# A change to a kernel

A Trainium2 kernel in raw Bass for eight cores. Each change is traced through the code before it is run; then its result is given, and at the end why.

## The inputs

From the reference program:

~~~python
D_MODEL = 4096
BATCH = 1
SEQ = 256
DEPTH = 2
CHUNK = 64
N_META = 16
EPS = 1e-6
NEG_INF = -1e30
A_HEADS = 32
A_KV_HEADS = 4
HEAD_DIM = 64
A_WIDTH = A_HEADS * HEAD_DIM
KV_WIDTH = A_KV_HEADS * HEAD_DIM
WINDOW = 128
WINDOW_CHUNKS = WINDOW // CHUNK
POOL_WINDOWS = (2, 4, 8, 16)
B_GROUPS = len(POOL_WINDOWS)
B_WIDTH = D_MODEL - A_WIDTH
B_GROUP_WIDTH = B_WIDTH // B_GROUPS
C_WIDTH = D_MODEL
CONV_WIDTH = 31
REL_BUCKETS = 32
REL_MAX_DIST = 128
N_EVEN = (DEPTH + 1) // 2
N_ODD = DEPTH // 2
AB_IN = A_WIDTH + 2 * KV_WIDTH + A_WIDTH + B_WIDTH + B_WIDTH
AB_SPLITS = (A_WIDTH, A_WIDTH + KV_WIDTH, A_WIDTH + 2 * KV_WIDTH,
             2 * A_WIDTH + 2 * KV_WIDTH, 2 * A_WIDTH + 2 * KV_WIDTH + B_WIDTH)
C_IN = 3 * C_WIDTH
kernel_name = "hybrid_swa_pool_conformer_trunk"
_drawn_inputs = setup_inputs
def setup_inputs(seed: int = 0) -> dict:
    key = jax.random.key(seed)
    ks = jax.random.split(key, 20)
    f32 = jnp.float32
    nrm = lambda k, shape, s: jax.random.normal(k, shape, f32) * s
    return {
        "x": nrm(ks[0], (BATCH, SEQ, D_MODEL), 1.0),
        "meta_tokens": nrm(ks[1], (N_META, D_MODEL), 1.0),
        "norm_g": 1.0 + nrm(ks[2], (DEPTH, D_MODEL), 0.02),
        "final_norm_g": 1.0 + nrm(ks[3], (D_MODEL,), 0.02),
        "rel_bias": nrm(ks[4], (REL_BUCKETS, A_HEADS), 0.5),
        "w_in_ab": nrm(ks[5], (N_EVEN, D_MODEL, AB_IN), D_MODEL ** -0.5),
        "attn_sinks": nrm(ks[6], (N_EVEN, A_HEADS), 0.5),
        "w_pool": nrm(ks[7], (N_EVEN, B_GROUPS, B_GROUP_WIDTH, B_GROUP_WIDTH), B_GROUP_WIDTH ** -0.5),
        "pool_scale": 1.0 + nrm(ks[8], (N_EVEN, B_WIDTH), 0.05),
        "w_out_ab": nrm(ks[9], (N_EVEN, A_WIDTH + B_WIDTH, D_MODEL), (A_WIDTH + B_WIDTH) ** -0.5),
        "w_in_c": nrm(ks[10], (N_ODD, D_MODEL, C_IN), D_MODEL ** -0.5),
        "dw_w": nrm(ks[11], (N_ODD, CONV_WIDTH, C_WIDTH), CONV_WIDTH ** -0.5),
        "dw_b": nrm(ks[12], (N_ODD, C_WIDTH), 0.02),
        "ln_g": 1.0 + nrm(ks[13], (N_ODD, C_WIDTH), 0.02),
        "ln_b": nrm(ks[14], (N_ODD, C_WIDTH), 0.02),
        "w_out_c": nrm(ks[15], (N_ODD, C_WIDTH, D_MODEL), C_WIDTH ** -0.5),
    }
def setup_inputs(seed=0):
    import zlib
    import numpy as np
    out = dict(_drawn_inputs(seed))
    spreads = {}
    factors = {'norm_g': 3.877,
     'final_norm_g': 8.048,
     'attn_sinks': 64.0,
     'pool_scale': 3.112,
     'dw_b': 4.754,
     'ln_g': 38.569,
     'ln_b': 37.122}
    for name, (base, spread) in spreads.items():
        noise = np.random.default_rng([zlib.crc32(name.encode()), seed]).standard_normal(out[name].shape)
        drawn = base * np.exp(spread * noise) if base else spread * noise
        out[name] = __import__('jax').numpy.asarray(drawn.astype(out[name].dtype))
    for name, factor in factors.items():
        out[name] = (out[name] * factor).astype(out[name].dtype)
    return out
~~~

## The kernel

This version passes the check below. Parts that the changes do not touch are left out, as marked.

~~~python
from contextlib import ExitStack
import math
import numpy as np
import concourse.bass as bass
from concourse import mybir
F32 = mybir.dt.float32
ALU = mybir.AluOpType
ACT = mybir.ActivationFunctionType
AX = mybir.AxisListType
P = 128
D = 4096
KB = D // P
META, SEQ, CHUNK = 16, 256, 64
HEADS, KV, HD = 32, 4, 64
SCALE = HD ** -0.5
TAPS = 31
POOL_W = (2, 4, 8, 16)
EPS = 1e-6
NEG = -1e30
CORES = 8
WORKERS = CORES // 2
NEW = SEQ // WORKERS
HOLD = 55
TG = 32
GROUPS = 3
OWN = GROUPS * TG
LEAD = 16
BAND = 3 * CHUNK
KEYS = BAND + META
OWN_AT = BAND - OWN
HN0 = OWN_AT - LEAD
HN = LEAD + OWN
SUMS = KEYS + GROUPS + 2
ROUNDS = 2 * GROUPS
HEADS_R = 4
RING = 10
ROW = 2
CH = 2048
STRIP = 512
STRIPS = CH // STRIP
UNITS = {"q": (1, 32), "kv": (1, 8), "ga": (1, 32), "gb": (1, 32), "u": (1, 32), "pool": (1, 4), "out0": (2, 32),
         "val": (2, 32), "gate": (2, 32), "gc": (2, 32), "out1": (2, 32)}
STAGES = (("q", 0), ("kv", 0), ("ga", 0), ("gb", 0), ("u", 0), ("out0", 0), ("out0", 1), ("val", 0), ("gate", 0),
          ("val", 1), ("gate", 1), ("gc", 0), ("gc", 1), ("out1", 0), ("out1", 1))
NCH = {name: n for name, (_, n) in UNITS.items()}
CHUNKS = sum(k * n for k, n in UNITS.values())
POOL_AFTER = ("out0", 0, 7)
COLS = {}
NCOL = 0
# ... lines 50 to 53 left out
EARLY = COLS["mask"]
MATS = ("ident", "same")
def streamed():
    order = []
    for name, k in STAGES:
        for j in range(NCH[name]):
            order.append((name, k, j))
            if (name, k, j) == POOL_AFTER:
                order.extend(("pool", 0, i) for i in range(NCH["pool"]))
    return order
PLACE = {chunk: c for c, chunk in enumerate(streamed())}
def place(name, k, j):
    return PLACE[name, k, j]
def end(name, k):
    return place(name, k, NCH[name] - 1) + 1
def transfers():
    out, c = [], 0
    while c < CHUNKS:
        n = 1 if c < 2 or c >= CHUNKS - 2 else ROW
        out.append((c, n))
        c += n
    return out
LANDED = {}
# ... lines 77 to 80 left out
def build(nc, works_in, wstream, xt, cols_in, bias_in, rows_in, mats_in, gf_in, out):
    with ExitStack() as ctx:
        def sb(name, shape):
            return ctx.enter_context(nc.sbuf_tensor(name, shape, F32))
        def sem(name):
            return ctx.enter_context(nc.semaphore(name))
        raw = sb("raw", [P, RING, CH])
        cols = sb("cols", [P, NCOL])
        mats = sb("mats", [P, len(MATS), P])
# ... lines 90 to 96 left out
        root1 = sb("root1", [P, 3, GROUPS])
# ... lines 98 to 105 left out
        def carver(store, size):
            at = 0
            def carve(n, start=None):
                nonlocal at
                at = (at if start is None else start) + n
                assert at <= size
                return store[:, at - n:at]
            return carve
        work = carver(sb("work", [P, 4 * KB * OWN]), 4 * KB * OWN)
# ... lines 115 to 121 left out
        d = work(GROUPS * STRIP).rearrange("p (g c) -> p g c", g=GROUPS)
        dT = work(GROUPS * STRIP).rearrange("p (g b c) -> p g b c", g=GROUPS, b=4)
        prod = work(2 * NEW * TAPS, 4 * 2 * STRIP).rearrange("p (k t s) -> p k t s", k=2, t=NEW)
        vv = work(GROUPS * STRIP).rearrange("p (g c) -> p g c", g=GROUPS)
        sg = work(GROUPS * STRIP).rearrange("p (g c) -> p g c", g=GROUPS)
        junk = work(STRIP)
        o = work(4 * STRIP, 4 * 2 * STRIP + 2 * NEW * TAPS).rearrange("p (n g c) -> p n g c", n=2, g=2)
        attn = carver(sb("attn", [P, 13696]), 13696)
# ... lines 130 to 141 left out
        pb = attn(4 * HN).rearrange("p (k t) -> p k t", k=4)
        yT = attn(KB * OWN, 0).rearrange("p (k t) -> p k t", k=KB)
        yb = attn(GROUPS * STRIP).rearrange("p (g c) -> p g c", g=GROUPS)
        uT = attn(2 * KB // 2 * OWN, 0).rearrange("p (n k t) -> p n k t", n=2, k=KB // 2)
        y = attn(KB * NEW).rearrange("p (k t) -> p k t", k=KB)
        sqc = attn(KB * NEW).rearrange("p (k t) -> p k t", k=KB)
        sgc = attn(2 * STRIP).rearrange("p (g c) -> p g c", g=2)
        ycT = attn(KB * NEW).rearrange("p (k t) -> p k t", k=KB)
        ps = ctx.enter_context(nc.psum_tensor("ps", [P, 8, STRIP], F32))
        def col(name, i=0, n=1):
            return cols[:, COLS[name] + i:COLS[name] + i + n]
        def mat(name):
            return mats[:, MATS.index(name), :]
        def blocks(name, k0, n, t):
            return col(name, k0, n).unsqueeze(2).broadcast_to([P, n, t])
        raw_full = [sem(f"raw_full{s}") for s in range(RING)]
        chunks_used = sem("chunks_used")
# ... lines 159 to 202 left out
        h_ready = sem("h_ready")
        h_squared = sem("h_squared")
        h_turned = sem("h_turned")
        h1T_ready = sem("h1T_ready")
        rms1_mm = sem("rms1_summed")
        rms1_out = sem("rms1_added")
        rstd1_ready = sem("rstd1_ready")
        val_out = sem("glu_value_ready")
        sig_done = sem("glu_sigmoid_ready")
        u_ready = sem("glu_ready")
        u_turned = sem("glu_turned")
        uT_ready = sem("glu_t_ready")
        conv_done = sem("conv_done")
        ln_mean_mm = sem("ln_mean_summed")
        centred = sem("ln_centred")
        ln_squared = sem("ln_squared")
        ln_var_mm = sem("ln_var_summed")
        ln_scaled = sem("ln_scaled")
        ln_silu = sem("ln_silu_ready")
        gate_c = sem("gate_c_ready")
        c_turned = sem("gate_c_turned")
        cT_ready = sem("gate_c_t_ready")
# ... lines 225 to 231 left out
        dve_step = sem("dve_step")
# ... lines 233 to 235 left out
        def _(sp):
            with sp.If(sp.value_load(works_in, min_val=0, max_val=1) == 1):
                def x_load(g):
                    sp.dma_start(xT[:, 4 * g:4 * g + 4, :], xt[:, 4 * g:4 * g + 4, :]).then_inc(x_loaded[g], 16)
                x_load(0)
                for i, (c, n) in enumerate(transfers()):
                    if c + n > RING:
                        sp.wait_ge(chunks_used, c + n - RING)
                    sp.dma_start(raw[:, c % RING:c % RING + n, :].rearrange("p n w -> p (n w)"),
                                 wstream[:, c:c + n, :].rearrange("p n w -> p (n w)")).then_inc(raw_full[c % RING], 16)
# ... lines 246 to 255 left out
        def _(pool):
            with pool.If(pool.value_load(works_in, min_val=0, max_val=1) == 1):
                nc.gpsimd.memset(ones[:, :], 1.0).then_inc(ones_set, 1)
                nc.gpsimd.memset(zero[:, :], 0.0).then_inc(ones_set, 1)
                nc.gpsimd.memset(sq_all[:, KEYS:], 1.0).then_inc(ones_set, 1)
                pool.wait_ge(bias_in_s, 16)
                pool.wait_ge(cols_in_s, 16)
                for g in range(GROUPS):
                    rows = bias[:, 8 * g:8 * g + 8, :]
                    nc.gpsimd.tensor_tensor(rows, rows,
                                            col("mask", KEYS * g, KEYS).unsqueeze(1).broadcast_to([P, 8, KEYS]),
                                            ALU.add).then_inc(bias_ready, 1)
        @block.tensor
        def _(pe):
            with pe.If(pe.value_load(works_in, min_val=0, max_val=1) == 1):
                def landed(c):
                    slot, count = LANDED[c]
                    pe.wait_ge(raw_full[slot], count)
                def unit(name, k, bank, stationary, groups, free=(), hooks=(), ready=(), onto=None):
                    hooks, ready = dict(hooks), dict(ready)
                    for j in range(NCH[name]):
                        for task in hooks.get(j, ()):
                            task()
                        if j == 0:
                            for s, n in free:
                                pe.wait_ge(s, n)
                            if onto is not None:
                                for i, g in enumerate(groups):
                                    nc.tensor.matmul(ps[:, bank + i, :], mat("ident"), onto(g), start=True, stop=False)
                        if j in ready:
                            pe.wait_ge(*ready[j])
                        c = place(name, k, j)
                        landed(c)
                        for i, g in enumerate(groups):
                            for s in range(STRIPS):
                                mm = nc.tensor.matmul(ps[TG * s:TG * s + TG, bank + i, :], stationary(j, s, g),
                                                      raw[:, c % RING, STRIP * s:STRIP * s + STRIP],
                                                      start=j == 0 and onto is None, stop=j == NCH[name] - 1)
                        mm.then_inc(chunks_used, 1)
                def own_x(kb, s, g):
                    return xT[:, kb, OWN_AT + TG * g:OWN_AT + TG * g + TG]
                def own(kb, s, g):
                    return hown[:, kb, LEAD + TG * g:LEAD + TG * g + TG]
# ... lines 299 to 313 left out
                    def nothing(bank, first):
                        return nc.tensor.matmul(ps[:, bank, :], ones[:, :], zero[:, :].broadcast_to([P, STRIP]),
                                                start=first, stop=not first)
# ... lines 317 to 336 left out
                def turn(bank, src, done, *waits):
                    def task():
                        for s, n in waits:
                            pe.wait_ge(s, n)
                        for b in range(4):
                            tr = nc.tensor.transpose(ps[:, bank, P * b:P * b + P], src[:, P * b:P * b + P],
                                                     mat("ident"))
                        tr.then_inc(done, 1)
                    return task
                def scores(r):
                    def task():
                        if r:
                            pe.wait_ge(ya_out, r)
                        else:
                            pe.wait_ge(qT_ready, GROUPS)
                        for par in range(2):
                            rows = slice(64 * par, 64 * par + 64)
                            for b in range(2):
                                for s in range(STRIPS):
                                    mm = nc.tensor.matmul(ps[TG * s:TG * s + TG, 6 + par, KEYS * b:KEYS * b + KEYS],
                                                          qT[rows, r // 2, 2 * (r % 2) + b, TG * s:TG * s + TG],
                                                          kT[rows, s, :], start=True, stop=True)
                        mm.then_inc(s_done, 1)
                    return task
                def probs_turn(r):
                    def task():
                        pe.wait_ge(exp_done, r + 1)
                        for e in range(HEADS_R):
                            nc.tensor.transpose(ps[:, 6, P * e:P * e + P], lg[:, e, 0:P], mat("ident"))
                            tr = nc.tensor.transpose(ps[0:KEYS - P, 7, P * e:P * e + P], lg[:, e, P:KEYS],
                                                     mat("ident"))
                        tr.then_inc(p_turned, 1)
                    return task
                def weighted_values(r):
                    def task():
                        pe.wait_ge(pt_ready, r + 1)
                        for e in range(HEADS_R):
                            par, b = e // 2, e % 2
                            for s in range(STRIPS):
                                out_ = ps[TG * s:TG * s + TG, 6, HD * (2 * b + par):HD * (2 * b + par) + HD]
                                lhs = slice(P * e + TG * s, P * e + TG * s + TG)
                                kv = slice(HD * s, HD * s + HD)
                                nc.tensor.matmul(out_, pt[:, 0, lhs], v[:, 0, kv], start=True, stop=False)
                                mm = nc.tensor.matmul(out_, pt[0:KEYS - P, 1, lhs], v[0:KEYS - P, 1, kv],
                                                      start=False, stop=True)
                        mm.then_inc(pv_done, 1)
                    return task
                def pool_products():
                    pe.wait_ge(dT_ready, GROUPS)
                    for j in range(NCH["pool"]):
                        c = place("pool", 0, j)
                        landed(c)
                        for g in range(GROUPS):
                            for s in range(STRIPS):
                                mm = nc.tensor.matmul(ps[TG * s:TG * s + TG, 3 + g, :], dT[:, g, j, TG * s:TG * s + TG],
                                                      raw[:, c % RING, STRIP * s:STRIP * s + STRIP],
                                                      start=j == 0, stop=j == NCH["pool"] - 1)
                        mm.then_inc(chunks_used, 1)
                def hidden_sums():
                    pe.wait_ge(h_squared, 2 * GROUPS)
                    pe.wait_ge(h1T_ready, 5)
                    for n in range(2):
                        mm = nc.tensor.matmul(ps[:, 6, 0:GROUPS], mat("same"), ssq[:, n, :], start=n == 0, stop=n == 1)
                    mm.then_inc(rms1_mm, 1)
                def channel_sums(src, bank, done, *waits):
                    def task():
                        for s, n in waits:
                            pe.wait_ge(s, n)
                        for kb in range(KB):
                            mm = nc.tensor.matmul(ps[:, bank, 0:NEW], ones[:, :], src[:, kb, :],
                                                  start=kb == 0, stop=kb == KB - 1)
                        mm.then_inc(done, 1)
                    return task
# ... lines 410 to 412 left out
                keys_values()
                pe.wait_ge(mats_in_s, 16)
                unit("ga", 0, 3, own, every, ready={0: (hn_ready, 4)}, hooks={
                    2: [turn(6, q[:, 0, :], q_turned, (q_copied, 1), (kT_ready, 1))],
# ... lines 417 to 439 left out
                unit("out0", 1, 3, lambda kb, s, g: yT[:, kb, TG * g:TG * g + TG], every, free=((yb_ready, 3),), hooks={
                    3: [turn(6, h[:, 0, 0, :], h_turned, (h_ready, 1), (ybT_ready, 2))],
                    4: [turn(7, h[:, 1, 0, :], h_turned, (h_ready, 2), (ybT_ready, 3))],
                    6: [turn(6, h[:, 2, 0, :], h_turned, (h_ready, 3), (h1T_ready, 1))]})
                def h1(kb, s, g):
                    return h1T[:, kb, TG * g:TG * g + TG]
                unit("val", 0, 0, h1, every, free=((h_ready, 3),), ready={0: (h1T_ready, 3), 16: (h1T_ready, 6)}, hooks={
                    3: [turn(7, h[:, 0, 1, :], h_turned, (h_ready, 4), (h1T_ready, 2))],
                    4: [turn(6, h[:, 1, 1, :], h_turned, (h_ready, 5), (h1T_ready, 3))],
                    6: [turn(7, h[:, 2, 1, :], h_turned, (h_ready, 6), (h1T_ready, 4))],
                    12: [hidden_sums]})
                unit("gate", 0, 3, h1, every, free=((h_ready, 6),))
                unit("val", 1, 0, h1, every, free=((val_out, 3),), hooks={
                    4: [turn(7, sg[:, 0, :], u_turned, (u_ready, 1), (h1T_ready, 6))],
                    6: [turn(6, sg[:, 1, :], u_turned, (u_ready, 2), (rms1_out, 1))],
                    8: [turn(7, sg[:, 2, :], u_turned, (u_ready, 3), (uT_ready, 1))]})
                unit("gate", 1, 3, h1, every, free=((sig_done, 3),))
                unit("gc", 0, 0, h1, every[1:], free=((val_out, 6),), hooks={
                    3: [turn(6, sg[:, 0, :], u_turned, (u_ready, 4), (uT_ready, 2))],
                    4: [turn(7, sg[:, 1, :], u_turned, (u_ready, 5), (uT_ready, 3))],
                    6: [turn(6, sg[:, 2, :], u_turned, (u_ready, 6), (uT_ready, 4))]})
                unit("gc", 1, 3, h1, every[1:], free=((sig_done, 6),), hooks={
                    3: [turn(7, sgc[:, 0, :], c_turned, (gate_c, 1), (uT_ready, 5))],
                    4: [turn(6, sgc[:, 1, :], c_turned, (gate_c, 2), (uT_ready, 6))],
                    9: [channel_sums(y, 7, ln_mean_mm, (conv_done, 2), (cT_ready, 1))],
                    16: [channel_sums(sqc, 6, ln_var_mm, (ln_squared, 1), (cT_ready, 2))]})
                def yc(kb, s, g):
                    return ycT[:, kb, TG * (g - 1):TG * g]
                unit("out1", 0, 0, yc, every[1:], free=((gate_c, 2),), onto=lambda g: h[:, g, 0, :],
                     ready={0: (yc_ready, 1), 16: (yc_ready, 2)}, hooks={
                    2: [turn(7, sgc[:, 0, :], c_turned, (gate_c, 3), (centred, 1))],
                    3: [turn(6, sgc[:, 1, :], c_turned, (gate_c, 4), (var_ready, 3))]})
                def first_sums():
                    pe.wait_ge(h2_squared, 2)
                    pe.wait_ge(cT_ready, 3)
                    nc.tensor.matmul(ps[:, 7, 0:2], mat("same"), ss2[:, 0, :], start=True, stop=False)
                unit("out1", 1, 3, yc, every[1:], free=((gate_c, 4),), onto=lambda g: h[:, g, 1, :],
                     hooks={6: [first_sums]})
                pe.wait_ge(h2_squared, 4)
                nc.tensor.matmul(ps[:, 7, 0:2], mat("same"), ss2[:, 1, :], start=False, stop=True).then_inc(rms2_mm, 1)
        @block.vector
        def _(dve):
            works = dve.value_load(works_in, min_val=0, max_val=1)
            with dve.If(works == 0):
                idle = raw[0:1, :, :]
                nc.vector.memset(idle, 0.0).then_inc(held, 1)
                for i in range(HOLD):
                    dve.wait_ge(held, i + 1)
                    nc.vector.tensor_tensor(idle, idle, idle, ALU.mult).then_inc(held, 1)
                dve.wait_ge(held, HOLD + 1)
            with dve.If(works == 1):
                steps = 0
                def after(ins):
                    nonlocal steps
                    steps += 1
                    ins.then_inc(dve_step, 1)
                    return steps
                def variance(src, r):
                    nc.vector.tensor_scalar(r[:, 0, :], src, 1.0 / D, EPS, ALU.mult, ALU.add).then_inc(var_ready, 1)
                def inverse_root(k, r):
                    var, t, root = r[:, 0, :], r[:, 1, :], r[:, 2, :]
                    dve.wait_ge(root_ready, k)
                    n = after(nc.vector.reciprocal(root, root))
                    dve.wait_ge(dve_step, n)
                    n = after(nc.vector.tensor_tensor(t, root, root, ALU.mult))
                    dve.wait_ge(dve_step, n)
                    n = after(nc.vector.scalar_tensor_tensor(t, t, -0.5, var, ALU.mult, ALU.mult))
                    dve.wait_ge(dve_step, n)
                    return nc.vector.scalar_tensor_tensor(root, t, 1.5, root, ALU.add, ALU.mult)
                def pool_tokens(k0):
                    src = hown[:, k0:k0 + 4, :]
                    a, w = src, 1
# ... lines 512 to 525 left out
                    def two(x):
                        return x.rearrange("p (a b) -> p a b", a=2)
# ... lines 528 to 541 left out
                def softmax_sum(r):
                    dve.wait_ge(exp_done, r + 1)
                    i = after(nc.vector.tensor_tensor(tot, sm, es, ALU.add))
                    dve.wait_ge(dve_step, i)
                    return after(nc.vector.reciprocal(rec, tot))
                def attention_out(r, i):
                    dve.wait_ge(pv_done, r + 1)
                    dve.wait_ge(dve_step, i)
                    at = 256 * (r % 2)
                    nc.vector.tensor_tensor(
                        ya[:, r // 2, at:at + 256].rearrange("p (b a c) -> p b a c", b=2, a=2),
                        ps[:, 6, 0:256].rearrange("p (b a c) -> p b a c", b=2, a=2),
                        rec.rearrange("p (a b) -> p b a", a=2).unsqueeze(3).broadcast_to([P, 2, 2, HD]),
                        ALU.mult).then_inc(ya_out, 1)
                def turned(bank):
                    return ps[:, bank, :].rearrange("p (b s t) -> p s b t", b=4, s=STRIPS)
                def by_strip(x, k0, g):
                    return x[:, k0:k0 + 16, TG * g:TG * g + TG].rearrange("p (s b) t -> p s b t", s=STRIPS)
                def scaled(name, k0):
                    return blocks(name, k0, 16, TG).rearrange("p (s b) t -> p s b t", s=STRIPS)
# ... lines 562 to 600 left out
                for g in range(GROUPS):
                    dve.wait_ge(gate_a, g + 1)
                    dve.wait_ge(ya_out, ROUNDS)
                    nc.vector.tensor_tensor(ya[:, g, :], ya[:, g, :], sga[:, g, :], ALU.mult).then_inc(ya_ready, 1)
                dve.wait_ge(chunks_used, end("pool", 0))
                for g in range(GROUPS):
                    dve.wait_ge(gate_b, g + 1)
                    nc.vector.tensor_tensor(yb[:, g, :], ps[:, 3 + g, :], yb[:, g, :], ALU.mult).then_inc(yb_ready, 1)
                for g, bank in enumerate((7, 6, 7)):
                    dve.wait_ge(yb_turned, g + 1)
                    nc.vector.tensor_tensor(by_strip(yT, 16, g), turned(bank), scaled("pscale", 0), ALU.mult)\
                        .then_inc(ybT_ready, 1)
                def hidden(n):
                    dve.wait_ge(chunks_used, end("out0", n))
                    for g in range(GROUPS):
                        nc.vector.tensor_tensor(h[:, g, n, :], ps[:, 3 * n + g, :], h[:, g, n, :], ALU.add)\
                            .then_inc(h_ready, 1)
                def hidden_t(n, *banks):
                    for g, bank in enumerate(banks):
                        dve.wait_ge(h_turned, GROUPS * n + g + 1)
                        nc.vector.tensor_tensor(by_strip(h1T, 16 * n, g), turned(bank), scaled("g1", 16 * n), ALU.mult)\
                            .then_inc(h1T_ready, 1)
                dve.wait_ge(h_in, 16)
                hidden(0)
# ... lines 625 to 627 left out
                dve.wait_ge(rms1_mm, 1)
                nc.vector.tensor_copy(ssum[:, :], ps[:, 6, 0:GROUPS]).then_inc(rms1_out, 1)
                dve.wait_ge(rms1_out, 1)
                variance(ssum[:, :], root1)
                inverse_root(2, root1).then_inc(rstd1_ready, 1)
                def glu(n):
                    for g in range(GROUPS):
                        dve.wait_ge(val_out, GROUPS * n + g + 1)
                        dve.wait_ge(sig_done, GROUPS * n + g + 1)
                        nc.vector.tensor_tensor(sg[:, g, :], vv[:, g, :], sg[:, g, :], ALU.mult).then_inc(u_ready, 1)
                def convolve(n):
                    dve.wait_ge(uT_ready, GROUPS * (n + 1))
                    for f in range(8):
                        k0 = 16 * n + 2 * f
                        first = uT[:, n, 2 * f:2 * f + 2, OWN - NEW - TAPS + 1:OWN]
                        windows = bass.AP(first.tensor, first.offset, [first.ap[0], first.ap[1], (1, NEW), (1, TAPS)])
                        taps = col("dww", TAPS * k0, 2 * TAPS).rearrange("p (k s) -> p k s", k=2).unsqueeze(2)
                        i = after(nc.vector.tensor_tensor(prod, windows, taps.broadcast_to([P, 2, NEW, TAPS]),
                                                          ALU.mult))
                        dve.wait_ge(dve_step, i)
                        i = after(nc.vector.tensor_reduce(y[:, k0:k0 + 2, :], prod, AX.X, ALU.add))
                        dve.wait_ge(dve_step, i)
                    yn = y[:, 16 * n:16 * n + 16, :]
                    nc.vector.tensor_tensor(yn, yn, blocks("dwb", 16 * n, 16, NEW), ALU.add).then_inc(conv_done, 1)
                for n in range(2):
                    glu(n)
                    convolve(n)
                def tokens(row):
                    return row.unsqueeze(1).broadcast_to([P, KB, NEW])
                dve.wait_ge(ln_mean_mm, 1)
                i = after(nc.vector.tensor_scalar(mu[:, :], ps[:, 7, 0:NEW], 1.0 / D, None, ALU.mult))
                dve.wait_ge(dve_step, i)
                dve.wait_ge(conv_done, 2)
                nc.vector.tensor_tensor(y, y, tokens(mu[:, :]), ALU.subtract).then_inc(centred, 1)
                dve.wait_ge(ln_var_mm, 1)
                variance(ps[:, 6, 0:NEW], root2)
                i = after(inverse_root(3, root2))
                dve.wait_ge(dve_step, i)
                i = after(nc.vector.tensor_tensor(y, y, tokens(root2[:, 2, :]), ALU.mult))
                dve.wait_ge(dve_step, i)
                i = after(nc.vector.tensor_tensor(y, y, blocks("lng", 0, KB, NEW), ALU.mult))
                dve.wait_ge(dve_step, i)
                nc.vector.tensor_tensor(y, y, blocks("lnb", 0, KB, NEW), ALU.add).then_inc(ln_scaled, 1)
                dve.wait_ge(ln_silu, 1)
                for n in range(2):
                    dve.wait_ge(cT_ready, 2 * n + 2)
                    k = slice(16 * n, 16 * n + 16)
                    nc.vector.tensor_tensor(ycT[:, k, :], ycT[:, k, :], y[:, k, :], ALU.mult).then_inc(yc_ready, 1)
                dve.wait_ge(gf_in_s, 16)
                for n in range(2):
# ... lines 678 to 689 left out
        def _(act):
            with act.If(act.value_load(works_in, min_val=0, max_val=1) == 1):
                def copy(dst, src, done):
                    nc.scalar.activation(dst, src, ACT.Copy).then_inc(done, 1)
                def root(k, r):
                    act.wait_ge(var_ready, k)
                    nc.scalar.activation(r[:, 2, :], r[:, 0, :], ACT.Sqrt).then_inc(root_ready, 1)
# ... lines 697 to 718 left out
                def exps(r):
                    act.wait_ge(nm_ready, r + 1)
                    for e in range(HEADS_R):
                        nc.scalar.activation(lg[:, e, :], lg[:, e, :], ACT.Exp, bias=nm[:, e:e + 1],
                                             accum_out=sm[:, e:e + 1])
                    act.wait_ge(sd_ready, r + 1)
                    nc.scalar.activation(es, sd, ACT.Exp).then_inc(exp_done, 1)
                def probs_t(r):
                    act.wait_ge(p_turned, r + 1)
                    nc.scalar.activation(pt[0:KEYS - P, 1, :], ps[0:KEYS - P, 7, :], ACT.Copy)
                    copy(pt[:, 0, :], ps[:, 6, :], pt_ready)
                def by_strip(x, k0, g):
                    return x[:, k0:k0 + 16, TG * g:TG * g + TG].rearrange("p (s b) t -> p s b t", s=STRIPS)
                def turned(bank):
                    return ps[:, bank, :].rearrange("p (b s t) -> p s b t", b=4, s=STRIPS)
                for r in range(3):
                    exps(r)
                    probs_t(r)
                act.wait_ge(chunks_used, end("ga", 0))
                for g in range(GROUPS):
                    nc.scalar.activation(sga[:, g, :], ps[:, 3 + g, :], ACT.Silu).then_inc(gate_a, 1)
# ... lines 740 to 742 left out
                for g, bank in enumerate((7, 6, 7)):
                    act.wait_ge(ya_turned, g + 1)
                    nc.scalar.activation(by_strip(yT, 0, g), turned(bank), ACT.Copy).then_inc(yaT_ready, 1)
                act.wait_ge(chunks_used, end("gb", 0))
                for g in range(GROUPS):
                    nc.scalar.activation(yb[:, g, :], ps[:, g, :], ACT.Silu).then_inc(gate_b, 1)
                act.wait_ge(chunks_used, end("u", 0))
                act.dma_start(h.rearrange("p g n c -> p (g n c)"), rows_in).then_inc(h_in, 16)
                act.dma_start(gf.rearrange("p n c -> p (n c)"), gf_in).then_inc(gf_in_s, 16)
# ... lines 752 to 756 left out
                for n in range(2):
                    for g in range(GROUPS):
                        act.wait_ge(h_ready, GROUPS * n + g + 1)
                        if n or g:
                            act.wait_ge(h_squared, GROUPS * n + g)
# ... lines 762 to 764 left out
                act.wait_ge(rstd1_ready, 1)
                def rstd1(g):
                    return root1[:, 2, g:g + 1]
                def value(n):
                    act.wait_ge(chunks_used, end("val", n))
                    if n:
                        act.wait_ge(u_ready, GROUPS * n)
                    for g in range(GROUPS):
                        nc.scalar.activation(vv[:, g, :], ps[:, g, :], ACT.Copy, scale=rstd1(g))\
                            .then_inc(val_out, 1)
                def gate(n):
                    act.wait_ge(chunks_used, end("gate", n))
                    if n:
                        act.wait_ge(u_turned, GROUPS * n)
                    for g in range(GROUPS):
                        nc.scalar.activation(sg[:, g, :], ps[:, 3 + g, :], ACT.Sigmoid, scale=rstd1(g))\
                            .then_inc(sig_done, 1)
                def glu_t(n, *banks):
                    for g, bank in enumerate(banks):
                        act.wait_ge(u_turned, GROUPS * n + g + 1)
                        nc.scalar.activation(by_strip(uT[:, n, :, :], 0, g), turned(bank), ACT.Copy)\
                            .then_inc(uT_ready, 1)
                def gate_silu(n):
                    act.wait_ge(chunks_used, end("gc", n))
                    if n:
                        act.wait_ge(c_turned, 2 * n)
                    for g in range(2):
                        nc.scalar.activation(sgc[:, g, :], ps[:, 3 * n + g, :], ACT.Silu, scale=rstd1(g + 1))\
                            .then_inc(gate_c, 1)
                def gate_t(n, *banks):
                    for g, bank in enumerate(banks):
                        act.wait_ge(c_turned, 2 * n + g + 1)
                        nc.scalar.activation(by_strip(ycT, 16 * n, g), turned(bank), ACT.Copy).then_inc(cT_ready, 1)
                value(0)
                gate(0)
                glu_t(0, 7, 6, 7)
                value(1)
                gate(1)
                glu_t(1, 6, 7, 6)
                gate_silu(0)
                gate_t(0, 7, 6)
                act.wait_ge(centred, 1)
                nc.scalar.activation(sqc, y, ACT.Square).then_inc(ln_squared, 1)
                root(3, root2)
                act.wait_ge(ln_scaled, 1)
# ... lines 810 to 812 left out
                for n in range(2):
                    if n:
                        act.wait_ge(h2_squared, 2)
                        nc.scalar.activation(warm[:, :], ones[:, 0:1], ACT.Sqrt)
                    act.wait_ge(chunks_used, end("out1", n))
                    for g in range(2):
                        if n or g:
# ... lines 820 to 831 left out
def buckets(rel):
    n = np.abs(rel)
    nf = np.maximum(n, 1).astype(np.float32)
    large = 8 + (np.log(nf / np.float32(8)) / np.float32(math.log(16.0)) * np.float32(8)).astype(np.int32)
    return np.where(rel > 0, 16, 0) + np.where(n < 8, n, np.minimum(large, 15))
def worker_tables(w):
    p0 = META + NEW * w - (OWN - NEW)
    keys = np.concatenate([np.arange(p0 + OWN - BAND, p0 + OWN), np.arange(META)])
    queries = np.arange(p0, p0 + OWN)
    chunk_q, chunk_k = (queries - META) // CHUNK, (keys - META) // CHUNK
    band = (keys[None] >= META) & (queries[:, None] >= META) & (chunk_k[None] <= chunk_q[:, None]) \
        & (chunk_k[None] >= chunk_q[:, None] - 1)
    seen = np.where(np.arange(KEYS)[None] >= BAND, True, band)
    mask = np.where(seen, 0.0, NEG).astype(np.float32)
    inv = np.array([1.0 / np.clip(queries + 1, 1, w_) for w_ in POOL_W], np.float32)
    return keys, queries, mask, buckets(keys[None] - queries[:, None]), inv
def kernel(**inputs):
# ... lines 849 to 851 left out
    w_ab, w_c = a["w_in_ab"][0], a["w_in_c"][0]
    def units(w):
        return w.reshape(KB, P, -1, CH).transpose(2, 0, 1, 3).reshape(-1, P, CH)
    kv = w_ab[:, 2048:2560].reshape(8, 4, P, STRIP).transpose(0, 2, 1, 3).reshape(8, P, CH)
    pool = a["w_pool"][0].reshape(4, 4, P, STRIP).transpose(1, 2, 0, 3).reshape(4, P, CH)
    parts = {"q": units(w_ab[:, 0:2048]), "kv": kv, "ga": units(w_ab[:, 2560:4608]), "u": units(w_ab[:, 4608:6656]),
             "gb": units(w_ab[:, 6656:8704]), "pool": pool, "out0": units(a["w_out_ab"][0]), "val": units(w_c[:, 0:D]),
             "gate": units(w_c[:, D:2 * D]), "gc": units(w_c[:, 2 * D:]), "out1": units(a["w_out_c"][0])}
    wstream = np.stack([parts[name][NCH[name] * k + j] for name, k, j in streamed()], 1)
    def chan(v):
        return v.reshape(-1, P).T
    def strips(v):
        return np.tile(v.reshape(GROUPS, TG, *v.shape[1:]).swapaxes(0, 1), (STRIPS,) + (1,) * v.ndim)
# ... lines 865 to 869 left out
    mats = np.stack([np.eye(P), t[:, None] == t[None]], 1).astype(np.float32)
# ... lines 871 to 873 left out
    for core in range(CORES):
# ... lines 875 to 886 left out
    aps = {k: nc.dram_tensor(k, v.shape, F32, kind="ExternalInput").ap() for k, v in in_maps[0].items()}
    for core in range(CORES):
        in_maps[core]["works"] = np.array([[core % 2 == 0]], np.int32)
    out = nc.dram_tensor("out_t", (P, 2, 2, STRIP), F32, kind="ExternalOutput").ap()
    works = nc.dram_tensor("works", (1, 1), mybir.dt.int32, kind="ExternalInput").ap()
# ... lines 892 to 898 left out
~~~

## The check

Each version is built for the chip and then run in the instruction-level simulator with its race detector on. The run must end, and the outputs must be finite and agree with the reference within bounds. A version can fail by a data race, a semaphore race, a deadlock, NaN or inf, wrong values, a read of memory that it has not written, or a refusal by the build. The simulator fills memory that was never written with NaN and refuses most reads of bytes that still belong to an earlier tile.

## Change 1, to the kernel above

~~~diff
--- before.py
+++ after.py
@@ -39,9 +39,9 @@
 STRIP = 512
 STRIPS = CH // STRIP
 UNITS = {"q": (1, 32), "kv": (1, 8), "ga": (1, 32), "gb": (1, 32), "u": (1, 32), "pool": (1, 4), "out0": (2, 32),
-         "val": (2, 32), "gate": (2, 32), "gc": (2, 32), "out1": (2, 32)}
-STAGES = (("q", 0), ("kv", 0), ("ga", 0), ("gb", 0), ("u", 0), ("out0", 0), ("out0", 1), ("val", 0), ("gate", 0),
-          ("val", 1), ("gate", 1), ("gc", 0), ("gc", 1), ("out1", 0), ("out1", 1))
+         "vg": (4, 32), "gc": (2, 32), "out1": (2, 32)}
+STAGES = (("q", 0), ("kv", 0), ("ga", 0), ("gb", 0), ("u", 0), ("out0", 0), ("out0", 1), ("gc", 0), ("vg", 0),
+          ("vg", 1), ("vg", 2), ("vg", 3), ("gc", 1), ("out1", 0), ("out1", 1))
 NCH = {name: n for name, (_, n) in UNITS.items()}
 CHUNKS = sum(k * n for k, n in UNITS.values())
 POOL_AFTER = ("out0", 0, 7)
@@ -122,7 +122,6 @@
         d = work(GROUPS * STRIP).rearrange("p (g c) -> p g c", g=GROUPS)
         dT = work(GROUPS * STRIP).rearrange("p (g b c) -> p g b c", g=GROUPS, b=4)
         prod = work(2 * NEW * TAPS, 4 * 2 * STRIP).rearrange("p (k t s) -> p k t s", k=2, t=NEW)
-        vv = work(GROUPS * STRIP).rearrange("p (g c) -> p g c", g=GROUPS)
         sg = work(GROUPS * STRIP).rearrange("p (g c) -> p g c", g=GROUPS)
         junk = work(STRIP)
         o = work(4 * STRIP, 4 * 2 * STRIP + 2 * NEW * TAPS).rearrange("p (n g c) -> p n g c", n=2, g=2)
@@ -142,8 +141,8 @@
         pb = attn(4 * HN).rearrange("p (k t) -> p k t", k=4)
         yT = attn(KB * OWN, 0).rearrange("p (k t) -> p k t", k=KB)
         yb = attn(GROUPS * STRIP).rearrange("p (g c) -> p g c", g=GROUPS)
-        uT = attn(2 * KB // 2 * OWN, 0).rearrange("p (n k t) -> p n k t", n=2, k=KB // 2)
-        y = attn(KB * NEW).rearrange("p (k t) -> p k t", k=KB)
+        uT = attn(2 * 8 * OWN, 0).rearrange("p (n k t) -> p n k t", n=2, k=8)
+        y = attn(KB * NEW, KB * OWN).rearrange("p (k t) -> p k t", k=KB)
         sqc = attn(KB * NEW).rearrange("p (k t) -> p k t", k=KB)
         sgc = attn(2 * STRIP).rearrange("p (g c) -> p g c", g=2)
         ycT = attn(KB * NEW).rearrange("p (k t) -> p k t", k=KB)
@@ -207,7 +206,6 @@
         rms1_mm = sem("rms1_summed")
         rms1_out = sem("rms1_added")
         rstd1_ready = sem("rstd1_ready")
-        val_out = sem("glu_value_ready")
         sig_done = sem("glu_sigmoid_ready")
         u_ready = sem("glu_ready")
         u_turned = sem("glu_turned")
@@ -443,29 +441,37 @@
                     6: [turn(6, h[:, 2, 0, :], h_turned, (h_ready, 3), (h1T_ready, 1))]})
                 def h1(kb, s, g):
                     return h1T[:, kb, TG * g:TG * g + TG]
-                unit("val", 0, 0, h1, every, free=((h_ready, 3),), ready={0: (h1T_ready, 3), 16: (h1T_ready, 6)}, hooks={
+                def turn_half(bank, at, g, *waits):
+                    def task():
+                        for s, n in waits:
+                            pe.wait_ge(s, n)
+                        for b in range(4):
+                            tr = nc.tensor.transpose(ps[:, bank, at + 64 * b:at + 64 * b + 64],
+                                                     sg[0:64, g, P * b:P * b + P], mats[0:64, MATS.index("ident"), 0:64])
+                        tr.then_inc(u_turned, 1)
+                    return task
+                def glu_turns(i, j0, *waits):
+                    return {j0: [turn_half(7, 0, 0, (u_ready, 3 * i + 1), waits[0])],
+                            j0 + 1: [turn_half(7, 256, 1, (u_ready, 3 * i + 2))],
+                            j0 + 2: [turn_half(6, 0, 2, (u_ready, 3 * i + 3), waits[1])]}
+                unit("gc", 0, 0, h1, every[1:], free=((h_ready, 3),), ready={0: (h1T_ready, 3), 16: (h1T_ready, 6)}, hooks={
                     3: [turn(7, h[:, 0, 1, :], h_turned, (h_ready, 4), (h1T_ready, 2))],
                     4: [turn(6, h[:, 1, 1, :], h_turned, (h_ready, 5), (h1T_ready, 3))],
                     6: [turn(7, h[:, 2, 1, :], h_turned, (h_ready, 6), (h1T_ready, 4))],
-                    12: [hidden_sums]})
-                unit("gate", 0, 3, h1, every, free=((h_ready, 6),))
-                unit("val", 1, 0, h1, every, free=((val_out, 3),), hooks={
-                    4: [turn(7, sg[:, 0, :], u_turned, (u_ready, 1), (h1T_ready, 6))],
-                    6: [turn(6, sg[:, 1, :], u_turned, (u_ready, 2), (rms1_out, 1))],
-                    8: [turn(7, sg[:, 2, :], u_turned, (u_ready, 3), (uT_ready, 1))]})
-                unit("gate", 1, 3, h1, every, free=((sig_done, 3),))
-                unit("gc", 0, 0, h1, every[1:], free=((val_out, 6),), hooks={
-                    3: [turn(6, sg[:, 0, :], u_turned, (u_ready, 4), (uT_ready, 2))],
-                    4: [turn(7, sg[:, 1, :], u_turned, (u_ready, 5), (uT_ready, 3))],
-                    6: [turn(6, sg[:, 2, :], u_turned, (u_ready, 6), (uT_ready, 4))]})
-                unit("gc", 1, 3, h1, every[1:], free=((sig_done, 6),), hooks={
-                    3: [turn(7, sgc[:, 0, :], c_turned, (gate_c, 1), (uT_ready, 5))],
-                    4: [turn(6, sgc[:, 1, :], c_turned, (gate_c, 2), (uT_ready, 6))],
-                    9: [channel_sums(y, 7, ln_mean_mm, (conv_done, 2), (cT_ready, 1))],
-                    16: [channel_sums(sqc, 6, ln_var_mm, (ln_squared, 1), (cT_ready, 2))]})
+                    16: [hidden_sums]})
+                unit("vg", 0, 3, h1, every, free=((h_ready, 6),), hooks={
+                    3: [turn(7, sgc[:, 0, :], c_turned, (gate_c, 1), (h1T_ready, 6))],
+                    4: [turn(6, sgc[:, 1, :], c_turned, (gate_c, 2), (rms1_out, 1))]})
+                unit("vg", 1, 0, h1, every, free=((gate_c, 2),), hooks=glu_turns(0, 4, (cT_ready, 1), (cT_ready, 2)))
+                unit("vg", 2, 3, h1, every, free=((u_ready, 3),), hooks=glu_turns(1, 4, (uT_ready, 2), (uT_ready, 3)))
+                unit("vg", 3, 0, h1, every, free=((u_ready, 6),), hooks=glu_turns(2, 4, (uT_ready, 5), (uT_ready, 6)))
+                unit("gc", 1, 3, h1, every[1:], free=((u_ready, 9),), hooks={
+                    **glu_turns(3, 3, (uT_ready, 8), (uT_ready, 9)),
+                    24: [channel_sums(y, 7, ln_mean_mm, (conv_done, 4), (uT_ready, 11))],
+                    30: [channel_sums(sqc, 6, ln_var_mm, (ln_squared, 1), (uT_ready, 12))]})
                 def yc(kb, s, g):
                     return ycT[:, kb, TG * (g - 1):TG * g]
-                unit("out1", 0, 0, yc, every[1:], free=((gate_c, 2),), onto=lambda g: h[:, g, 0, :],
+                unit("out1", 0, 0, yc, every[1:], free=((u_ready, 12),), onto=lambda g: h[:, g, 0, :],
                      ready={0: (yc_ready, 1), 16: (yc_ready, 2)}, hooks={
                     2: [turn(7, sgc[:, 0, :], c_turned, (gate_c, 3), (centred, 1))],
                     3: [turn(6, sgc[:, 1, :], c_turned, (gate_c, 4), (var_ready, 3))]})
@@ -630,34 +636,35 @@
                 dve.wait_ge(rms1_out, 1)
                 variance(ssum[:, :], root1)
                 inverse_root(2, root1).then_inc(rstd1_ready, 1)
-                def glu(n):
+                def glu(i):
+                    bank = 3 - 3 * (i % 2)
                     for g in range(GROUPS):
-                        dve.wait_ge(val_out, GROUPS * n + g + 1)
-                        dve.wait_ge(sig_done, GROUPS * n + g + 1)
-                        nc.vector.tensor_tensor(sg[:, g, :], vv[:, g, :], sg[:, g, :], ALU.mult).then_inc(u_ready, 1)
-                def convolve(n):
-                    dve.wait_ge(uT_ready, GROUPS * (n + 1))
-                    for f in range(8):
-                        k0 = 16 * n + 2 * f
-                        first = uT[:, n, 2 * f:2 * f + 2, OWN - NEW - TAPS + 1:OWN]
+                        dve.wait_ge(sig_done, GROUPS * i + g + 1)
+                        nc.vector.scalar_tensor_tensor(sg[0:64, g, :], ps[0:64, bank + g, :], root1[0:64, 2, g:g + 1],
+                                                       sg[0:64, g, :], ALU.mult, ALU.mult).then_inc(u_ready, 1)
+                def convolve(i):
+                    dve.wait_ge(uT_ready, GROUPS * (i + 1))
+                    for f in range(4):
+                        k0 = 8 * i + 2 * f
+                        first = uT[:, i % 2, 2 * f:2 * f + 2, OWN - NEW - TAPS + 1:OWN]
                         windows = bass.AP(first.tensor, first.offset, [first.ap[0], first.ap[1], (1, NEW), (1, TAPS)])
                         taps = col("dww", TAPS * k0, 2 * TAPS).rearrange("p (k s) -> p k s", k=2).unsqueeze(2)
-                        i = after(nc.vector.tensor_tensor(prod, windows, taps.broadcast_to([P, 2, NEW, TAPS]),
-                                                          ALU.mult))
-                        dve.wait_ge(dve_step, i)
-                        i = after(nc.vector.tensor_reduce(y[:, k0:k0 + 2, :], prod, AX.X, ALU.add))
-                        dve.wait_ge(dve_step, i)
-                    yn = y[:, 16 * n:16 * n + 16, :]
-                    nc.vector.tensor_tensor(yn, yn, blocks("dwb", 16 * n, 16, NEW), ALU.add).then_inc(conv_done, 1)
-                for n in range(2):
-                    glu(n)
-                    convolve(n)
+                        i_ = after(nc.vector.tensor_tensor(prod, windows, taps.broadcast_to([P, 2, NEW, TAPS]),
+                                                           ALU.mult))
+                        dve.wait_ge(dve_step, i_)
+                        i_ = after(nc.vector.tensor_reduce(y[:, k0:k0 + 2, :], prod, AX.X, ALU.add))
+                        dve.wait_ge(dve_step, i_)
+                    yn = y[:, 8 * i:8 * i + 8, :]
+                    nc.vector.tensor_tensor(yn, yn, blocks("dwb", 8 * i, 8, NEW), ALU.add).then_inc(conv_done, 1)
+                for i in range(4):
+                    glu(i)
+                    convolve(i)
                 def tokens(row):
                     return row.unsqueeze(1).broadcast_to([P, KB, NEW])
                 dve.wait_ge(ln_mean_mm, 1)
                 i = after(nc.vector.tensor_scalar(mu[:, :], ps[:, 7, 0:NEW], 1.0 / D, None, ALU.mult))
                 dve.wait_ge(dve_step, i)
-                dve.wait_ge(conv_done, 2)
+                dve.wait_ge(conv_done, 4)
                 nc.vector.tensor_tensor(y, y, tokens(mu[:, :]), ALU.subtract).then_inc(centred, 1)
                 dve.wait_ge(ln_var_mm, 1)
                 variance(ps[:, 6, 0:NEW], root2)
@@ -765,24 +772,22 @@
                 act.wait_ge(rstd1_ready, 1)
                 def rstd1(g):
                     return root1[:, 2, g:g + 1]
-                def value(n):
-                    act.wait_ge(chunks_used, end("val", n))
-                    if n:
-                        act.wait_ge(u_ready, GROUPS * n)
+                def gate(i):
+                    act.wait_ge(chunks_used, end("vg", i))
+                    if i:
+                        act.wait_ge(u_turned, GROUPS * i)
+                    bank = 3 - 3 * (i % 2)
                     for g in range(GROUPS):
-                        nc.scalar.activation(vv[:, g, :], ps[:, g, :], ACT.Copy, scale=rstd1(g))\
-                            .then_inc(val_out, 1)
-                def gate(n):
-                    act.wait_ge(chunks_used, end("gate", n))
-                    if n:
-                        act.wait_ge(u_turned, GROUPS * n)
-                    for g in range(GROUPS):
-                        nc.scalar.activation(sg[:, g, :], ps[:, 3 + g, :], ACT.Sigmoid, scale=rstd1(g))\
-                            .then_inc(sig_done, 1)
-                def glu_t(n, *banks):
-                    for g, bank in enumerate(banks):
-                        act.wait_ge(u_turned, GROUPS * n + g + 1)
-                        nc.scalar.activation(by_strip(uT[:, n, :, :], 0, g), turned(bank), ACT.Copy)\
+                        nc.scalar.activation(sg[0:64, g, :], ps[64:128, bank + g, :], ACT.Sigmoid,
+                                             scale=root1[64:128, 2, g:g + 1]).then_inc(sig_done, 1)
+                def glu_t(i):
+                    if i >= 2:
+                        act.wait_ge(conv_done, i - 1)
+                    for g, (bank, at) in enumerate(((7, 0), (7, 256), (6, 0))):
+                        act.wait_ge(u_turned, GROUPS * i + g + 1)
+                        nc.scalar.activation(
+                            uT[:, i % 2, :, TG * g:TG * g + TG].rearrange("p (s b) t -> p s b t", s=2),
+                            ps[:, bank, at:at + 256].rearrange("p (b s t) -> p s b t", b=4, s=2), ACT.Copy)\
                             .then_inc(uT_ready, 1)
                 def gate_silu(n):
                     act.wait_ge(chunks_used, end("gc", n))
@@ -795,14 +800,11 @@
                     for g, bank in enumerate(banks):
                         act.wait_ge(c_turned, 2 * n + g + 1)
                         nc.scalar.activation(by_strip(ycT, 16 * n, g), turned(bank), ACT.Copy).then_inc(cT_ready, 1)
-                value(0)
-                gate(0)
-                glu_t(0, 7, 6, 7)
-                value(1)
-                gate(1)
-                glu_t(1, 6, 7, 6)
                 gate_silu(0)
                 gate_t(0, 7, 6)
+                for i in range(4):
+                    gate(i)
+                    glu_t(i)
                 act.wait_ge(centred, 1)
                 nc.scalar.activation(sqc, y, ACT.Square).then_inc(ln_squared, 1)
                 root(3, root2)
@@ -854,9 +856,10 @@
         return w.reshape(KB, P, -1, CH).transpose(2, 0, 1, 3).reshape(-1, P, CH)
     kv = w_ab[:, 2048:2560].reshape(8, 4, P, STRIP).transpose(0, 2, 1, 3).reshape(8, P, CH)
     pool = a["w_pool"][0].reshape(4, 4, P, STRIP).transpose(1, 2, 0, 3).reshape(4, P, CH)
+    glu = units(w_c[:, 0:2 * D].reshape(D, 2, 4, CH // 2).swapaxes(1, 2).reshape(D, 2 * D))
     parts = {"q": units(w_ab[:, 0:2048]), "kv": kv, "ga": units(w_ab[:, 2560:4608]), "u": units(w_ab[:, 4608:6656]),
-             "gb": units(w_ab[:, 6656:8704]), "pool": pool, "out0": units(a["w_out_ab"][0]), "val": units(w_c[:, 0:D]),
-             "gate": units(w_c[:, D:2 * D]), "gc": units(w_c[:, 2 * D:]), "out1": units(a["w_out_c"][0])}
+             "gb": units(w_ab[:, 6656:8704]), "pool": pool, "out0": units(a["w_out_ab"][0]), "vg": glu,
+             "gc": units(w_c[:, 2 * D:]), "out1": units(a["w_out_c"][0])}
     wstream = np.stack([parts[name][NCH[name] * k + j] for name, k, j in streamed()], 1)
     def chan(v):
         return v.reshape(-1, P).T
~~~

### Trace

1. The diff, in order.
- `UNITS`/`STAGES`: val and gate become `vg` (4 x 32); `gc` 0 moves ahead of them.
- Work carve: `vv` is removed, so `sg` and `junk` move down 1536 words.
- Attn carve: `uT` becomes two halves of 8 blocks; `y` is pinned at `KB * OWN`.
- Semaphores: `val_out` is removed.
- PE: `turn_half`, `glu_turns`, new units, banks 0-5 alternating, banks 6 and 7 for turns.
- DVE: `glu` reads PSUM directly; `convolve` runs four times; `conv_done` reaches 4.
- ACT: `value` is removed; `gate` and `glu_t` are rewritten; `gate_silu(0)` runs first.
- Host: `glu` interleaves value and gate columns.

2. Stream. Old val+gate: 2*32 + 2*32 = 128 chunks. New: 4*32 = 128. `CHUNKS` is unchanged, and `place` and `parts` share the index 32*k + j. `reshape(D, 2, 4, 1024).swapaxes(1, 2)` gives each unit i value columns 1024i..1024i+1023, then the same gate columns. Strips 0,1 (partitions 0:64) hold values and strips 2,3 (64:128) hold gates, as `sg[0:64]` and `ps[64:128]` expect.

3. Space. `prod` occupies 2*64*31 = 3968 words from 4096, ending at 8064. `sg` is now 8064..9600 and `junk` 9600..10112, within 12288. `o` is 8064..10112, so `o[1,1]` now covers exactly `junk`, which used to sit at 11136. Could a final square write `junk` while `o[1,1]` is written? The deciding lines of the final output and squares are left out, so this stays open and carries little weight. `sg` under `o`: the last turns of `sg` are in `gc` 1, before `out1`, so that overlap is ordered.

4. Attn. `uT` is 2*8*96 = 1536 words from 0; `y` starts at 3072, where it started before (2*16*96 = 3072). `sqc`, `sgc` and `ycT` keep their addresses. `sgc` and `ycT` are now written earlier, after `act.wait_ge(chunks_used, end("gc", 0))`. PE has finished both out0 units by then, so `yT` and the turned `yb` are consumed.

5. Unit `gc` 0, banks 0 and 1. `free=((h_ready, 3),)` covers the reads of `hidden(0)`. Hooks 3, 4, 6 produce `h_turned` 4..6, and `ready[16]` needs `h1T_ready` 6. `hidden_sums` at 16 waits `h_squared` 6 and `h1T_ready` 5, the reader of bank 6. `rms1_out` and `rstd1_ready` follow. No cycle.

6. Unit `vg` 0, banks 3-5, free at `h_ready` 6. Hook 3 writes bank 7 after `h1T_ready` 6; hook 4 writes bank 6 after `rms1_out` 1. ACT runs `gate_silu(0)` then `gate_t(0, 7, 6)`, meeting `c_turned` 1 and 2 there. `vg` 1 takes banks 0-2 after `gate_c` 2, which closes the silu reads.

7. Gate and product, i=0: bank = 3. ACT reads `ps[64:128, 3+g]` and writes `sg[0:64, g]`. Input and output start at 64 and 0; the scale `root1[64:128]` matches the input's partitions and holds the same token sum through `same`. DVE waits `sig_done` g+1 before reading bank 3+g, so ACT and DVE are in different banks. The DVE instruction has one PSUM tensor input; `sg` and the pointer scalar both start at partition 0. `root1` was finished before `rstd1_ready`, which ACT waited for before any `sig_done`. i=1 uses bank 0, i=3 bank 0.

8. Reuse of banks 0-5 and `sg`. `vg` 2 waits `u_ready` 3, `vg` 3 waits 6, `gc` 1 waits 9, `out1` 0 waits 12: each is the last DVE read of its banks, itself behind the ACT read. `gate(i)` waits `u_turned` 3i before overwriting `sg`.

9. Turn shape. Input `sg[0:64, g, 128 columns]`, identity [64,64], output [128,64]. The four blocks fill 256 columns as (b, s=2, t=32). ACT stores block 4s+b, channel 1024i + 512s + 128b + p, matching `k0 = 8 * i + 2 * f`.

10. Banks 6 and 7 in `glu_turns`. For i=0, j=4: `turn_half(7, 0, 0, (u_ready, 1), (cT_ready, 1))` writes bank 7 columns 0:256 and makes `u_turned` 1. ACT then waits `u_turned` 1 and reads `ps[:, 7, 0:256]`, raising `uT_ready` 1 at its end. At j=5: `j0 + 1: [turn_half(7, 256, 1, (u_ready, 3 * i + 2))]` writes bank 7 columns 256:512. Does anything make PE wait for ACT's first read? Its only wait is `u_ready` 2, raised by DVE from `sig_done` 2. ACT raised `sig_done` 2 and 3 in `gate(0)`, before `glu_t(0)`; DVE has no wait on `uT_ready` inside `glu(0)`. The chunk waits come from DMA, which depends on `chunks_used`, not on ACT. Nothing orders the PE write after the ACT read.

11. The columns are disjoint, so bytes do not overlap. The Trainium skill's PSUM page says that two engines on one bank and quadrant collide even at different addresses, reads included, and asks for a guard by bank. Both accesses span all 128 partitions. Twelve matmuls of chunk 4 lie between the two turns, but that is time, not an ordering.

12. Later trips. i=1: the first turn waits `uT_ready` 2, covering both old halves of bank 7; the second waits only `u_ready` 5. i=2: ACT also waits `conv_done` 1 before its first read, which can push it later toward the second turn. i=3: j=4 waits only `u_ready` 11, while the read for `uT_ready` 10 may wait on `conv_done` 2. The same gap recurs four times. Bank 6 has one turn per trip and is guarded by `cT_ready` 2, then `uT_ready` 3, 6, 9.

13. `uT` reuse. `glu_t(2)` waits `conv_done` 1 and `glu_t(3)` waits 2, exactly the convolutions that read those halves. DVE's `glu(3)` follows `convolve(2)`, which needs `uT_ready` 9, turned in `vg` 3. No cycle.

14. Tail. In `gc` 1 the turns at 3, 4, 5 give `u_turned` 12; `channel_sums` at 24 waits `conv_done` 4 and `uT_ready` 11 (last bank 7 reader); that at 30 waits `ln_squared` 1 and `uT_ready` 12. `out1` 0 needs `yc_ready` 1, with `cT_ready` 2 long met; hooks 2, 3 supply `c_turned` 3 and 4. `y` is complete at 4 x 8 blocks. The sequence ends.

15. Weighing. Values, shapes and waits agree elsewhere. The one supported fault is bank 7, shared by ACT's read of the first half and PE's write of the second with no ordering, first at i=0. The overlap of `junk` with `o` is unproved. The expected failure is a PSUM bank conflict; the doubt is whether disjoint columns, well apart in time, are reported.

Verdict before the run: it fails with a data race (chance of passing: 35 in 100).

### Result

The version failed with a data race.

~~~text
PsumBankConflict: PSUM bank conflict (core 0): PE WRITE(ps) and the earlier Activation READ(ps) both use PSUM bank 7, partitions 0-31, and nothing orders them: the earlier instruction is Activation instruction #95 and engine PE is only synchronized with Activation instructions through #93.
Prior Instruction I-7589 : ACT Activation wait:S[glu_turned]>=1 out=[dt.float32@attn_set:[[13696, 128], [96, 8], [1, 32]]] in=[dt.float32@ps_set+3584:[[4096, 128], [32, 2], [64, 4], [1, 32]], 0, 1, 0] func=ActivationFunctionType.Copy  update:S[glu_t_ready]++1
Current Instruction I-4554 :  PE Matmult wait:S[glu_ready]>=2 out=[dt.float32@ps_set+3840:[[4096, 128], [1, 64]]] in=[dt.float32@mats_set:[[256, 64], [1, 64]], dt.float32@work_set+8576:[[12288, 64], [1, 128]]] start_tensor_calc=True stop_tensor_calc=True is_transpose=True tile_size=(64, 128) tile_position=(0, 0) 
~~~

## Trying a fix

Step 10 found this fault. Activation #95, waiting glu_turned 1 and raising glu_t_ready, is its first read of bank 7; the PE Matmult at ps_set+3840, behind glu_ready 2, is its second turn. The conflict is at partitions 0-31; PE is synchronized only through #93.

~~~diff
--- before.py
+++ after.py
@@ -453,5 +453,5 @@
                 def glu_turns(i, j0, *waits):
                     return {j0: [turn_half(7, 0, 0, (u_ready, 3 * i + 1), waits[0])],
-                            j0 + 1: [turn_half(7, 256, 1, (u_ready, 3 * i + 2))],
+                            j0 + 1: [turn_half(7, 256, 1, (u_ready, 3 * i + 2), (uT_ready, 3 * i + 1))],
                             j0 + 2: [turn_half(6, 0, 2, (u_ready, 3 * i + 3), waits[1])]}
                 unit("gc", 0, 0, h1, every[1:], free=((h_ready, 3),), ready={0: (h1T_ready, 3), 16: (h1T_ready, 6)}, hooks={
~~~

`uT_ready` 3i+1 is raised by the read of bank 7's first half, so all four trips are guarded. The new wait closes no cycle: the turn at `j0` already supplies `u_turned` 3i+1, and the `conv_done` that ACT needs precedes that trip's `glu` on DVE. The main risk is a second fault, chiefly `junk` under `o[1,1]`, whose ordering rests on left-out lines. Chance of passing: 84 in 100.

The patched version passed the check.

The run confirms that waiting for `uT_ready` 3i+1 clears the report and exposes no second one; no chip ran it. The patch cures the fault and keeps both halves in bank 7. It gives up the overlap of the second turn with ACT's first read. "its first read of bank 7" is false: `gate_t(0, 7, 6)` reads that bank before; #95 is the first read of a half turn. The forecast's `junk` risk rested on left-out lines.

## Why change 1 failed

Bank and partitions decide the case, by the check and by the Trainium skill's PSUM page, per bank and quadrant. Before, the `sg` turns used banks 7, 6, 7, the third held by `(uT_ready, 1)`, then 6, 7, 6, the third held by `(uT_ready, 4)`. Change 1 puts the first two turns of each trip into bank 7 and holds the second by `u_ready` 3i+2 alone, which says nothing of ACT's read of the first.

A chip could be harmed: overlapping accesses raise `PSUM_COLLISION`, and the reader mostly gets wrong data. Whether they overlap in time was not run.

The trace in hindsight. The verdict before the run was right. Step 10 decided it, and step 11 supplied the bank rule. Step 12 is false where `conv_done` 1 "can push it later toward the second turn". The first turn of i=2 needs `u_ready` 7, which DVE raises in `glu(2)`, after `convolve(1)`, so even `conv_done` 2 comes earlier in DVE's queue. The same holds for "may wait on `conv_done` 2" at i=3: `u_ready` 10 follows `convolve(2)`. The gap itself does recur at each of the four i.

The result settles that disjoint columns of one bank are reported. Step 3 rested on left-out lines; the patched version keeps that overlap of `junk` with `o`, and the check did not object.

To carry over. When a change packs two PE outputs into one PSUM bank and they share a quadrant, check that the other engine's read of the first is ordered against the second write, even where the columns are disjoint. The write can come after that read, through a wait on the reader's count or on that of a later compute instruction of its engine, or the read can wait for both writes.
